# A change to a kernel

A Trainium2 kernel in raw Bass. Each change is traced through the code before it is run; then its result is given, and at the end why.

## The inputs

From the reference program:

~~~python
D_MODEL = 1024
BATCH = 1
SEQ = 512
DEPTH = 2
GRID_W = 64
CTX_LEN = 256
HEAD_DIM = 128
A_Q_HEADS = 4
A_KV_HEADS = 2
B_Q_HEADS = 4
B_KV_HEADS = 2
A_GROUP = A_Q_HEADS // A_KV_HEADS
B_GROUP = B_Q_HEADS // B_KV_HEADS
A_QW = A_Q_HEADS * HEAD_DIM
A_KVW = A_KV_HEADS * HEAD_DIM
B_QW = B_Q_HEADS * HEAD_DIM
B_KVW = B_KV_HEADS * HEAD_DIM
ATTN_SECTIONS = (A_QW, A_KVW, A_KVW, B_QW, B_KVW, B_KVW)
ATTN_IN = A_QW + 2 * A_KVW + B_QW + 2 * B_KVW
ATTN_MIX = A_QW + B_QW
ATTN_SCALE = HEAD_DIM ** -0.5
Q_BLOCK = 128
WINDOW = 128
ROPE_THETA = 10000.0
ROPE_AXIS_DIM = HEAD_DIM // 2
GLA_HEADS = 4
GLA_KEY_DIM = D_MODEL // 2
GLA_VAL_DIM = D_MODEL
GLA_DK = GLA_KEY_DIM // GLA_HEADS
GLA_DV = GLA_VAL_DIM // GLA_HEADS
GLA_IN = 2 * GLA_KEY_DIM + 2 * GLA_VAL_DIM
GLA_GATE_RANK = 16
GLA_GATE_NORM = 16.0
GLA_CHUNK = 64
D_FF = 2816
CONV_W = 3
N_ATTN_LAYERS = (DEPTH + 1) // 2
N_GLA_LAYERS = DEPTH // 2
DEEPNORM_ALPHA = (2 * DEPTH) ** 0.25
EPS = 1e-6
def setup_inputs(seed: int = 0) -> dict:
    key = jax.random.key(seed)
    ks = jax.random.split(key, 23)
    def nrm(k, shape, scale):
        return jax.random.normal(k, shape, jnp.float32) * scale
    d, f = D_MODEL, D_FF
    na, ng = N_ATTN_LAYERS, N_GLA_LAYERS
    return {
        'x': nrm(ks[0], (BATCH, SEQ, d), 1.0),
        'c': nrm(ks[1], (BATCH, d), 1.0),
        'ctx': nrm(ks[2], (BATCH, CTX_LEN, d), 1.0),
        'c_ctx': nrm(ks[3], (d,), 1.0),
        'ada_w': nrm(ks[4], (DEPTH, d, 6 * d), 0.5 * d ** -0.5),
        'ada_b': nrm(ks[5], (DEPTH, 6 * d), 0.01),
        'ln_g': 1.0 + nrm(ks[6], (DEPTH, 2, d), 0.02),
        'ln_b': nrm(ks[7], (DEPTH, 2, d), 0.02),
        'ffn_w_up': nrm(ks[8], (DEPTH, d, 2 * f), d ** -0.5),
        'ffn_conv_w': nrm(ks[9], (DEPTH, CONV_W, 2 * f), CONV_W ** -0.5),
        'ffn_conv_b': nrm(ks[10], (DEPTH, 2 * f), 0.01),
        'ffn_w_down': nrm(ks[11], (DEPTH, f, d), DEEPNORM_BETA * f ** -0.5),
        'attn_w_in': nrm(ks[12], (na, d, ATTN_IN), d ** -0.5),
        'attn_q_norm': 1.0 + nrm(ks[13], (na, HEAD_DIM), 0.02),
        'attn_k_norm': 1.0 + nrm(ks[14], (na, HEAD_DIM), 0.02),
        'attn_sink': nrm(ks[15], (na, B_Q_HEADS), 0.5),
        'attn_w_out': nrm(ks[16], (na, ATTN_MIX, d), DEEPNORM_BETA * ATTN_MIX ** -0.5),
        'gla_w_in': nrm(ks[17], (ng, d, GLA_IN), d ** -0.5),
        'gla_w_a1': nrm(ks[18], (ng, 2, d, GLA_GATE_RANK), d ** -0.5),
        'gla_w_a2': nrm(ks[19], (ng, 2, GLA_GATE_RANK, GLA_KEY_DIM), GLA_GATE_RANK ** -0.5),
        'gla_b_a': 1.0 + nrm(ks[20], (ng, 2, GLA_KEY_DIM), 0.5),
        'gla_head_norm': 1.0 + nrm(ks[21], (ng, GLA_DV), 0.02),
        'gla_w_out': nrm(ks[22], (ng, GLA_VAL_DIM, d), DEEPNORM_BETA * GLA_VAL_DIM ** -0.5),
    }
def setup_inputs(seed=0):
    import zlib
    import numpy as np
    out = dict(_drawn_inputs(seed))
    spreads = {}
    factors = {'ctx': 4.134,
     'c_ctx': 3.07,
     'ada_b': 8.0,
     'ffn_conv_b': 25.443,
     'attn_q_norm': 8.0,
     'attn_k_norm': 8.0,
     'attn_sink': 64.0,
     'gla_w_a1': 3.751,
     'gla_w_a2': 3.864,
     'gla_b_a': 3.005,
     'gla_head_norm': 46.752}
    for name, (base, spread) in spreads.items():
        noise = np.random.default_rng([zlib.crc32(name.encode()), seed]).standard_normal(out[name].shape)
        drawn = base * np.exp(spread * noise) if base else spread * noise
        out[name] = jnp.asarray(drawn.astype(out[name].dtype))
    for name, factor in factors.items():
        out[name] = (out[name] * factor).astype(out[name].dtype)
    return out
~~~

## The kernel

This version passes the check below. Parts that the changes do not touch are left out, as marked.

~~~python
from contextlib import ExitStack, nullcontext
import concourse.bass as bass
from concourse import mybir
FP32 = mybir.dt.float32
FP32R = mybir.dt.float32r
ALU = mybir.AluOpType
ACT = mybir.ActivationFunctionType
AX = mybir.AxisListType
P = 128
D_MODEL = 1024
KT = D_MODEL // P
LAT = 512
CTX = 256
TOK = LAT + CTX
GRID_W = 64
HEAD_DIM = 128
# ... lines 17 to 20 left out
FT = D_FF // P
FF_GROUPS = (8, 8, 6)
CONV_W = 3
GLA_HEADS = 4
GLA_RANK = 16
GLA_CHUNK = 128
GLA_LEVELS = 7
# ... lines 28 to 34 left out
N_ATTN_IN = 16
S_ATTN_OUT = N_ATTN_IN
# ... lines 37 to 45 stand in the diff
ADA_TILES = 48
SH1, SC1, G1, SH2, SC2, G2 = range(0, ADA_TILES, KT)
PAIR_AFTER = (3, 4, 6, 7, 9, 10, 12, 13, 14)
FIRST_PAIRS = [(first + 2 * m) // 2 for m in range(KT // 2) for first in (SH1, SC1)]
# ... lines 50 to 52 left out
VEC = {}
# ... lines 54 to 60 left out
        self.engine, self.sem, self.n, self.extra = engine, sem, 0, 0
# ... lines 62 to 72 left out
def trunk(nc, x_in, vec_in, rep_in, slabs_in, first_in, ada_in, rope_in, band_in, eye_in, a2_in, level_in, out):
    ctx = ExitStack()
    with ctx:
# ... lines 76 to 86 left out
        x_hi = place("x_hi", [KT, TOK], FP32R)
        x_lo = place("x_lo", [KT, TOK], FP32R)
# ... lines 89 to 91 left out
        raw_at = top[0]
# ... lines 93 to 114 left out
        def scratch(at, *shapes, dtype=FP32):
            got = []
            for name, shape in shapes:
                size = 4
                for n in shape:
                    size *= n
                got.append(nc.alloc_sbuf_tensor_at(name, [P, *shape], dtype, offset=at))
                at += (size + 31) // 32 * 32
            assert at <= nc.sbuf_usable_end, (shapes, at, nc.sbuf_usable_end)
            return got, at
# ... lines 125 to 136 left out
        [junk_f], _ = scratch(free_at + 7 * 4 * TOK, ("junk_f", [KT * P]))
        [gla_v, cum], _ = scratch(hid_at, ("gla_v", [TOK // P, 8 * P]), ("cum", [2, GLA_HEADS, TOK]))
        [a2, restart], _ = scratch(ada_at, ("a2", [2, GLA_HEADS * P]), ("restart", [TOK]))
        [gla_g], _ = scratch(ada_at, ("gla_g", [KT, LAT]))
        [gla_k, gla_q], gla_at = scratch(free_at, ("gla_k", [GLA_HEADS, TOK]), ("gla_q", [GLA_HEADS, LAT]))
        [soft], _ = scratch(gla_at, ("soft", [2, TOK]))
# ... lines 143 to 160 stand in the diff
                 "hid_ready", "act_seq", "dve_seq", "pool_seq", "out_done", "ssq_done", "squared", "normed",
                 "roped", "rope_p", "v_turned", "v_copied", "score_done", "shift_done", "exp_done",
# ... lines 163 to 169 stand in the diff
                 "var_done", "std2", "less_mean", "mean_done", "rms_done", "spread", "r_done", "squared_h",
                 "added", "sink_done", "key_r"]
        sem = {n: ctx.enter_context(nc.semaphore(n)) for n in names}
# ... lines 173 to 185 left out
        def square(h):
            return square_a[:, h % 3, :]
# ... lines 188 to 194 stand in the diff
            return h_res[:, 4 * z + c, LAT:TOK]
        def ada_bank(tile):
            return pm[2 + tile % 4 // 2][:, 512 * (tile % 2):512 * (tile % 2) + 2]
        def spread_r(a, b):
            return pm[2][:, a:b]
        def spread_m(a, b):
# ... lines 201 to 208 stand in the diff
            m = 1 << b
            v = (cum[:, z, h, 0:LAT] if src is None else src).rearrange("p (n t) -> p n t", t=2 * m)
            mid = m - 1 if z == 0 else m
            return v[:, :, 0:m], v[:, :, m:2 * m], v[:, :, mid:mid + 1].to_broadcast([P, LAT // (2 * m), m])
        def chunks(v):
            return v.rearrange("p (n t) -> p n t", t=GLA_CHUNK)
        @block.sync
        def _(sp):
# ... lines 217 to 297 left out
            sp.wait_ge(sem["gram_done"], LEVELS * GLA_HEADS)
# ... lines 299 to 309 left out
        def _(pe):
            def slab(base, i, u, hi, lo, tokens, tiles=KT, ready=None, value=0):
                s = base + u + i * 4
                slot, out_p = (base + u) % 2, pm[(base + u) % 2]
                pe.wait_ge(sem["split_lo"], s + 1)
                if not (isinstance(s, int) and s < 2):
                    pe.wait_ge(sem["psum_free"], s - 1)
                for k in range(tiles):
                    if ready is not None:
                        pe.wait_ge(ready, value + k + 1)
                    ks = slice(k * P, (k + 1) * P)
                    for w, x in ((w_hi, hi), (w_hi, lo), (w_lo, hi)):
                        for a, b in HALVES if tokens == TOK else HALVES[:1]:
                            last = pe.matmul(out_p[:, a:b], w[slot][:, ks], x[:, k, a:b],
                                             start=(k == 0 and w is w_hi and x is hi),
                                             stop=(k == tiles - 1 and w is w_lo))
                last.then_inc(sem["slab_done"], 1)
# ... lines 327 to 333 left out
                            pe.wait_ge(sem["psum_free"], base)
# ... lines 335 to 398 left out
            pe.wait_ge(sem["psum_free"], N_ATTN_IN)
# ... lines 400 to 479 left out
                pe.wait_ge(sem["psum_free"], s - 1)
# ... lines 481 to 484 left out
                pe.wait_ge(sem["psum_free"], s)
# ... lines 486 to 509 left out
            def logits(j):
                z, h = j // GLA_HEADS, j % GLA_HEADS
                if j == 0:
                    pe.wait_ge(sem["low_done"], 1)
                    pe.wait_ge(sem["a2_in"], 16)
                    pe.wait_ge(sem["h_ready"], 2 * KT)
                if j >= 2:
                    pe.wait_ge(sem["ld_done"], j - 1)
                for a, b in HALVES:
                    last = pe.matmul(pm[2 + j % 2][:, a:b], a2[0:2 * GLA_RANK, z, h * P:(h + 1) * P],
# ... lines 520 to 547 stand in the diff
                pe.wait_ge(sem["k_done"], q + 1)
                if q >= 1:
                    pe.wait_ge(sem["k_copied"], q)
                for j, c in enumerate(SCAN[q % 2]):
                    last = pe.transpose(pm[2][:, j * P:(j + 1) * P], k_out[:, c * P:(c + 1) * P], eye[:, :])
                last.then_inc(sem["k_turned"], 1)
            def chunk_states(q):
                h = q // 2
                pe.wait_ge(sem["k_copied"], q + 1)
                if q >= 1:
                    pe.wait_ge(sem["s_done"], 5 * q)
                if h >= 1:
                    pe.wait_ge(sem["o_scaled"], 2 * h)
                for j, c in enumerate(SCAN[q % 2]):
                    last = pe.matmul(state_sum(j), k_tok[:, j, :], gla_v[:, c, 2 * h * P:2 * (h + 1) * P],
                                     start=True, stop=True)
                last.then_inc(sem["s_prod"], 1)
            def gram(h, lv):
                n = LEVELS * h + lv
# ... lines 567 to 580 stand in the diff
                    pe.wait_ge(sem["level_used"], LEVELS * (h + 1))
                    pe.wait_ge(sem["q_done"], h + 1)
                    pe.wait_ge(sem["s_done"], 10 * (h + 1))
                for piece in pieces:
                    vt = piece // 2
                    v0 = (2 * h + vt) * P
                    for c in (2 * (piece % 2), 2 * (piece % 2) + 1):
                        dst = pm[3][:, 512 * vt + c * P:512 * vt + (c + 1) * P]
                        cs = slice(c * P, (c + 1) * P)
# ... lines 590 to 592 left out
                if 3 in pieces:
                    last.then_inc(sem["o_done"], 1)
            def head_sums(h):
                pe.wait_ge(sem["o_sq"], 2 * (h + 1))
                for t in range(LAT // P):
                    for vt in range(2):
                        last = pe.matmul(pm[1][:, 512 + t:513 + t], o_buf[:, vt, t * P:(t + 1) * P], ones[:, 0:1],
                                         start=(vt == 0), stop=(vt == 1))
                last.then_inc(sem["o_ssq"], 1)
# ... lines 602 to 605 left out
                last.then_inc(sem["o_spread"], 1)
# ... lines 607 to 625 stand in the diff
                if k == 3:
                    head_sums(GLA_HEADS - 1)
                if k == 6:
                    head_spread(GLA_HEADS - 1)
            first_slabs(S_GLA_OUT, o_hi2, o_lo2, LAT, [(k, sem["o_ready"], k + 1) for k in range(KT)],
# ... lines 631 to 637 left out
        def _(act):
            order = Order(act, sem["act_seq"])
            def split(s, slot):
                act.wait_ge(raw_in[slot % 4], 16 * (s // 4 + 1) if isinstance(s, int) else s)
                act.activation(w_hi[slot % 2][:, :], raw[slot % 4][:, :], ACT.Copy).then_inc(sem["split_hi"], 1)
            def step(base, i, u, evacuate, first=False):
                s = base + u + 4 * i
                act.wait_ge(sem["slab_done"], s + 1)
                if first:
                    evacuate(s, i, u, pm[(base + u) % 2])
                nxt = base + u + 2
                if not (isinstance(s, int) and s + 2 >= N_SLABS):
                    act.wait_ge(raw_in[nxt % 4], 16 * (nxt // 4 + 1) + 16 * i)
                    act.activation(w_hi[nxt % 2][:, :], raw[nxt % 4][:, :], ACT.Copy).then_inc(sem["split_hi"], 1)
                if not first:
                    evacuate(s, i, u, pm[(base + u) % 2])
# ... lines 654 to 661 left out
            def modulate(n, first, tokens, scale, shift):
                act.wait_ge(sem["x_ready"], first + n - 3)
                for c, (a, b) in enumerate(HALVES if tokens == TOK else HALVES[:1]):
                    last = act.activation(mod_t[:, n % 4, a:b], h_res[:, n, a:b], ACT.Identity,
                                          bias=shift[:, n, c:c + 1], scale=scale[:, n, c:c + 1])
# ... lines 667 to 670 left out
            for n in range(KT):
# ... lines 672 to 675 left out
                for c, (a, b) in enumerate(HALVES):
                    last = act.activation(mod_t[:, n % 4, a:b], h_res[:, n, a:b], ACT.Identity,
                                          bias=mods[:, 0, SH1 + n, c:c + 1], scale=mods[:, 0, SC1 + n, c:c + 1])
# ... lines 679 to 681 left out
                act.activation(qkv[:, s, :], src[:, 0:TOK], ACT.Copy).then_inc(sem["psum_free"], 1)
# ... lines 683 to 734 left out
                    last.then_inc(sem["psum_free"], 1)
# ... lines 736 to 749 left out
            def norm_phase(c, tokens):
# ... lines 751 to 753 left out
                if c == 3:
                    for n in range(KT):
                        act.wait_ge(sem["centred"], KT * c + n + 1)
                        act.activation(h_res[:, n, 0:tokens], h_res[:, n, 0:tokens], ACT.Identity, bias=col("ln_b", KT * c + n),
                                       scale=col("ln_g", KT * c + n)).then_inc(sem["h_ready"], 1)
# ... lines 759 to 767 left out
            def ffn(base, layer, tokens):
                s0 = base
                done = FT * layer
                for g, tiles in enumerate(FF_GROUPS):
                    with act.Fori(0, tiles // 2) as i:
                        for u in range(4):
                            def evacuate(s, i, u, src):
                                j = sum(FF_GROUPS[:g]) + 2 * i + u // 2
                                tile = j + FT * (u % 2)
                                pair = done + 2 * i + u // 2
                                acc = (acc_g, acc_v)[u % 2]
                                act.wait_ge(sem["acc_free"], pair + 1)
                                act.activation(acc[:, 0:tokens], src[:, 0:tokens], ACT.Identity,
                                               bias=vec[:, bass.ds(VEC["conv_b"] + 2 * FT * layer + tile, 1)],
                                               scale=vec[:, bass.ds(VEC["conv_w"] + 2 * FT * (CONV_W * layer + 1) + tile, 1)]
                                               ).then_inc(sem["lin_done"], 1)
                                if u % 2 == 1:
                                    act.wait_ge(sem["psum_free"], s)
                                    act.activation(acc_g[:, 0:tokens], acc_g[:, 0:tokens], ACT.Silu).then_inc(
                                        sem["silu_done"], 1)
                                    act.wait_ge(sem["acc_free"], pair + 2)
                                    act.activation(hid_hi[:, bass.ds(2 * i + u // 2, 1), 0:tokens],
                                                   hid_f[:, 0:tokens].rearrange("p (a b) -> p a b", a=1), ACT.Copy).then_inc(sem["hid_split"], 1)
# ... lines 791 to 797 left out
            def take_low(s, i, u, src):
                act.activation(low[0:2 * GLA_RANK, :], src[0:2 * GLA_RANK, 0:TOK], ACT.Copy).then_inc(sem["psum_free"], 1)
                act.wait_ge(sem["psum_free"], s + 1)
                act.sem_inc(sem["low_done"], 1)
            def take_key(s, i, u, src):
                act.activation(gla_k[:, u - 1, :], src[:, 0:TOK], ACT.Copy).then_inc(sem["psum_free"], 1)
            def softplus(h):
                both_ways = (2 * h, 2 * h + 1)
                for j in both_ways:
                    act.wait_ge(sem["logit_done"], j + 1)
                    if j >= 2:
                        act.wait_ge(sem["ld_done"], j - 1)
                    act.activation(soft[:, j % 2, :], pm[2 + j % 2][:, 0:TOK], ACT.Abs, bias=col("b_a", j)).then_inc(
                        sem["abs_done"], 1)
                for j in both_ways:
                    act.wait_ge(sem["abs_done"], j + 1)
                    order.mark(act.activation(soft[:, j % 2, :], soft[:, j % 2, :], ACT.Exp, scale=-1.0))
# ... lines 815 to 824 stand in the diff
                    act.wait_ge(sem["v_turned"], TOK // P + u - 1 + 4 * i)
                    act.activation(v_turn[:, u % 2, :], src[:, 0:TOK], ACT.Copy).then_inc(sem["psum_free"], 1)
                def copy_value(u):
                    act.wait_ge(sem["v_turned"], TOK // P + u + 1 + 4 * i)
                    act.activation(gla_v[:, :, bass.ds(4 * P * i + u * P, P)],
# ... lines 830 to 863 stand in the diff
                    act.wait_ge(sem["split_lo"], S_GLA_OUT)
                else:
                    act.wait_ge(sem["s_prod"], q)
# ... lines 867 to 875 stand in the diff
                if h >= 1:
                    act.wait_ge(sem["level_used"], n)
                if h >= 2:
                    act.wait_ge(sem["o_done"], h - 1)
                act.activation(pairs[:, h % 2, :], level_bank(n), ACT.Copy, scale=2.0).then_inc(sem["level_used"], 1)
            def square_output(h):
                act.wait_ge(sem["o_done"], h + 1)
                if h >= 1:
                    act.wait_ge(sem["o_ready"], 2 * h)
                for vt in range(2):
                    act.activation(o_buf[:, vt, :], pm[3][:, 512 * vt:512 * (vt + 1)], ACT.Square).then_inc(sem["o_sq"], 1)
            def output_std(h):
                act.wait_ge(sem["o_ssq"], h + 1)
                act.activation(small[:, 2, 0:4], pm[1][:, 512:516], ACT.Sqrt, bias=col("eps"), scale=1.0 / (2 * P)).then_inc(
                    sem["o_std"], 1)
            def copy_rms(h):
                act.wait_ge(sem["o_spread"], h + 1)
                if h >= 1:
                    act.wait_ge(sem["o_scaled"], 2 * h)
                act.activation(o_r[:, :], pm[1][:, 512:1024], ACT.Copy).then_inc(sem["o_r_copied"], 1)
            def finish_head(h):
                for vt in range(2):
                    act.wait_ge(sem["o_gated"], 2 * h + vt + 1)
# ... lines 899 to 922 stand in the diff
                if h >= 1:
                    finish_head(h - 1)
            square_output(GLA_HEADS - 1)
            output_std(GLA_HEADS - 1)
            copy_rms(GLA_HEADS - 1)
            finish_head(GLA_HEADS - 1)
# ... lines 929 to 933 left out
        def _(dve):
            order = Order(dve, sem["dve_seq"])
            def rest(s, nxt, i=0):
                dve.wait_ge(sem["split_hi"], s + 1)
                dve.tensor_tensor(w_lo[nxt % 2][:, :], raw[nxt % 4][:, :], w_hi[nxt % 2][:, :].bitcast(FP32),
                                  ALU.subtract).then_inc(sem["split_lo"], 1)
            def step(base, i, u, evacuate=None, first=False):
                s = base + u + 4 * i
                if first:
                    evacuate(s, i, u, pm[(base + u) % 2])
                if not (isinstance(s, int) and s + 2 >= N_SLABS):
                    rest(s + 2, base + u + 2)
                if evacuate is not None and not first:
                    evacuate(s, i, u, pm[(base + u) % 2])
# ... lines 948 to 960 left out
            def take_pair(tile, src):
                got = mods[:, :, :, :].rearrange("p l n c -> p (l n) c")[:, bass.ds(tile, 2), :]
                bias = col("ada_b", tile, 2).unsqueeze(2).to_broadcast([P, 2, 2])
# ... lines 964 to 1009 left out
                dve.wait_ge(sem["psum_free"], h + 1)
# ... lines 1011 to 1102 left out
                    dve.wait_ge(sem["psum_free"], s + 1)
# ... lines 1104 to 1209 left out
                                last.then_inc(sem["psum_free"], 1)
                                if u % 2 == 1:
                                    dve.wait_ge(sem["psum_free"], s + 1)
# ... lines 1213 to 1236 left out
            def decays(j):
                z, h = j // GLA_HEADS, j % GLA_HEADS
                dve.wait_ge(sem["abs_done"], j + 1)
                if j >= 1:
                    dve.wait_ge(sem["ld_done"], j)
                order.mark(dve.tensor_scalar(clipped[:, :], pm[2 + j % 2][:, 0:TOK], col("b_a", j), 0.0, ALU.add, ALU.min))
                order.wait()
                dve.wait_ge(sem["log_done"], j + 1)
                order.mark(dve.tensor_tensor(clipped[:, :], clipped[:, :], soft[:, j % 2, :], ALU.subtract))
                order.wait()
                order.mark(dve.tensor_tensor_scan(cum[:, z, h, :], restart[:, :], clipped[:, :], 0.0, ALU.mult, ALU.add))
                order.wait()
                last = dve.tensor_copy(chunk_sum[:, z, h, :].unsqueeze(2), chunks(cum[:, z, h, :])[:, :, P - 1:P])
                if z == 1:
                    order.mark(last)
                    order.wait()
# ... lines 1253 to 1291 stand in the diff
                if h >= 1:
                    dve.wait_ge(sem["o_done"], h)
                for j in range(5):
                    n = 5 * q + j
                    dst, src = state(z, STATE[z][j]), state_sum(j)
                    if j == 0:
                        dve.tensor_copy(dst, src).then_inc(sem["s_done"], 1)
                    else:
                        dve.wait_ge(sem["s_done"], n)
# ... lines 1301 to 1311 stand in the diff
            def scale_output(h):
                dve.wait_ge(sem["o_r_copied"], h + 1)
                for vt in range(2):
                    dve.scalar_tensor_tensor(o_buf[:, vt, :], pm[3][:, 512 * vt:512 * (vt + 1)], col("head_norm", vt),
                                             o_r[:, :], ALU.mult, ALU.mult).then_inc(sem["o_scaled"], 1)
            def output_low(h):
                for vt in range(2):
# ... lines 1319 to 1345 stand in the diff
            output_rms(GLA_HEADS - 1)
            scale_output(GLA_HEADS - 1)
            output_low(GLA_HEADS - 1)
            fuse(2)
            residual_phase(S_GLA_OUT, LAT, ALPHA, norm=2)
# ... lines 1351 to 1354 left out
        def _(pool):
            order = Order(pool, sem["pool_seq"])
            def low_part(first, tokens):
                for n in range(KT):
                    pool.wait_ge(sem["x_hi_done"], first + n + 1)
                    pool.tensor_tensor(x_lo[:, n, 0:tokens], mod_t[:, n % 4, 0:tokens], x_hi[:, n, 0:tokens].bitcast(FP32),
                                       ALU.subtract).then_inc(sem["x_ready"], 1)
            for s in range(N_ATTN_IN):
                if s < 6:
                    pool.wait_ge(sem["psum_free"], s + 1)
                    if s >= 3:
                        pool.wait_ge(sem["ssq_done"], s - 2)
                    pool.tensor_tensor(square(s), qkv[:, s, :], qkv[:, s, :], ALU.mult).then_inc(sem["squared"], 1)
# ... lines 1368 to 1379 left out
            sums_phase(1, TOK)
            low_part(2 * KT, TOK)
# ... lines 1382 to 1388 stand in the diff
                    last = pool.tensor_tensor(q_in[z][:, :], q_in[z][:, :], gla_q[:, h, :], ALU.mult)
                last.then_inc(sem["q_done"], 1)
            def gate_output(h):
                for vt in range(2):
                    pool.wait_ge(sem["o_scaled"], 2 * h + vt + 1)
                    pool.tensor_tensor(o_buf[:, vt, :], o_buf[:, vt, :], gla_g[:, 2 * h + vt, :], ALU.mult).then_inc(
# ... lines 1395 to 1418 stand in the diff
            pool.wait_ge(sem["o_ready"], KT)
# ... lines 1420 to 1423 left out
def _units():
    heads = [("b", h) for h in range(N_HEADS)] + [("a", h) for h in range(N_HEADS)]
    for group, h in heads:
        kv = h // (N_HEADS // N_KV)
        for q0 in (0, P, LAT, 2 * P, 3 * P, LAT + P):
            band = None
            if q0 >= LAT:
                keys = [(LAT, TOK)]
            elif group == "a":
                keys = [(0, LAT), (LAT, TOK)]
            else:
                lo, hi = max(q0 - P, 0), min(q0 + 2 * P, LAT)
                keys = [(lo, hi), (LAT, TOK)]
                band = ([(0, 0)] if lo < q0 else []) + ([(hi - P - lo, 2 * P)] if hi > q0 + P else [])
            spans, at = [], 0
            for a, b in keys:
                while a < b:
                    n = min(b - a, 512 - at % 512)
                    spans.append((at, a, a + n))
                    at, a = at + n, a + n
# ... lines 1444 to 1448 left out
def _slabs(attn_w_in, attn_w_out, gla_w_in, gla_w_a1, gla_w_out, ffn_w_up, ffn_w_down):
    import numpy as np
    def cut(w, n, rows=None):
        w = w[:, n * P:(n + 1) * P] if rows is None else w[rows[0] * P:rows[1] * P, n * P:(n + 1) * P]
        full = np.zeros((KT * P, P), w.dtype)
        full[:w.shape[0], :w.shape[1]] = w
        return full.reshape(KT, P, P).transpose(1, 0, 2).reshape(P, KT * P)
    def ffn(layer):
        got, first = [], 0
        for tiles in FF_GROUPS:
            for j in range(first, first + tiles):
                got += [cut(ffn_w_up[layer], j), cut(ffn_w_up[layer], FT + j)]
            got += [cut(ffn_w_down[layer], n, (first, first + tiles)) for n in range(KT)]
            first += tiles
# ... lines 1463 to 1469 stand in the diff
    return a.reshape(-1, P).T
def kernel(x, c, ctx, c_ctx, ada_w, ada_b, ln_g, ln_b, ffn_w_up, ffn_conv_w, ffn_conv_b, ffn_w_down,
           attn_w_in, attn_q_norm, attn_k_norm, attn_sink, attn_w_out,
           gla_w_in, gla_w_a1, gla_w_a2, gla_b_a, gla_head_norm, gla_w_out):
# ... lines 1474 to 1481 left out
    got = run_bass_kernel_spmd(nc, [arrays], core_ids=[0]).results[0]["out"]
    return np.ascontiguousarray(np.asarray(got).transpose(2, 1, 0).reshape(1, LAT, D_MODEL))
def build(nc, arrays):
    args = [nc.dram_tensor(n, a.shape, mybir.dt.from_np(a.dtype), kind="ExternalInput").ap() for n, a in arrays.items()]
    args.append(nc.dram_tensor("out", [P, KT, LAT], FP32, kind="ExternalOutput").ap())
    trunk(nc, *args)
def _arrays(np, x, c, ctx, c_ctx, ada_w, ada_b, ln_g, ln_b, ffn_w_up, ffn_conv_w, ffn_conv_b, ffn_w_down,
# ... lines 1489 to 1495 left out
        _columns(gla_b_a), _columns(gla_head_norm), np.full((P, 1), EPS, np.float32)], axis=1)
# ... lines 1497 to 1511 left out
    first, second = np.arange(P)[:, None], np.arange(P)[None, :]
    level = []
# ... lines 1514 to 1520 stand in the diff
        "first_ada": first_ada, "ada": ada, "rope": rope, "band": band, "eye": np.eye(P), "a2": a2,
        "level": np.stack(level, axis=1)}
    return {n: np.ascontiguousarray(a, dtype=np.float32) for n, a in out.items()}
~~~

## The check

Each version is built for the chip and then run in the instruction-level simulator with its race detector on. The run must end, and the outputs must be finite and agree with the reference within bounds. A version can fail by a data race, a semaphore race, a deadlock, NaN or inf, wrong values, a read of memory that it has not written, or a refusal by the build. The simulator fills memory that was never written with NaN and refuses most reads of bytes that still belong to an earlier tile.

## Change 1, to the kernel above

~~~diff
--- before.py
+++ after.py
@@ -37,9 +37,10 @@
 S_FFN0 = S_ATTN_OUT + KT
 N_FFN = 2 * FT + KT * len(FF_GROUPS)
 S_GLA = S_FFN0 + N_FFN
-N_GLA_ALL = 1 + 4 + 8
-N_GLA_LAT = 4 + 8
-S_GLA_OUT = S_GLA + N_GLA_ALL + N_GLA_LAT
+S_GLA_Q = S_GLA + 1 + GLA_HEADS
+S_GLA_V = S_GLA_Q + GLA_HEADS
+S_GLA_G = S_GLA_V + KT
+S_GLA_OUT = S_GLA_G + KT
 S_FFN1 = S_GLA_OUT + KT
 S_LAST_UP = S_FFN0 + 2 * (FF_GROUPS[0] + FF_GROUPS[1]) + 2 * KT
 N_SLABS = S_FFN1 + N_FFN
@@ -143,18 +144,18 @@
         [clipped, low], _ = scratch(cond_rep_at, ("clipped", [TOK]), ("low", [TOK]))
         [v_turn], _ = scratch(gla_at, ("v_turn", [2, TOK]))
         [k_out], k_out_end = scratch(cond_rep_at, ("k_out", [TOK]))
-        level = nc.alloc_sbuf_tensor_at("level", [P, 2 * GLA_LEVELS, P], mybir.dt.uint8, offset=k_out_end)
-        [q_in0], q_in_end = scratch(k_out_end + 2 * GLA_LEVELS * P, ("q_in0", [LAT]))
+        level = nc.alloc_sbuf_tensor_at("level", [P, GLA_LEVELS, P], mybir.dt.uint8, offset=k_out_end)
+        [q_in0], q_in_end = scratch(k_out_end + GLA_LEVELS * P, ("q_in0", [LAT]))
         assert q_in_end <= cond_rep_at + 8 * KT * P
         [q_in1, o_buf], _ = scratch(gla_at, ("q_in1", [LAT]), ("o_buf", [2, LAT]))
         q_in = [q_in0, q_in1]
-        both_b = nc.alloc_sbuf_tensor_at("both_b", [P, 2, LAT], FP32, offset=raw_at + 3 * 4 * KT * P)
+        sides2 = nc.alloc_sbuf_tensor_at("sides2", [P, 2, LAT], FP32, offset=raw_at + 3 * 4 * KT * P)
         k_tok = nc.alloc_sbuf_tensor_at("k_tok", [P, 5, P], FP32, offset=raw_at)
-        [level_f], _ = scratch(gla_at, ("level_f", [2 * GLA_LEVELS, P]))
+        [level_f], _ = scratch(gla_at, ("level_f", [GLA_LEVELS, P]))
         [chunk_sum, decay], _ = scratch(sums_at, ("chunk_sum", [2, GLA_HEADS, 6]), ("decay", [2, GLA_HEADS, 6]))
         [o_hi2, o_lo2], at = scratch(x_at, ("o_hi2", [KT, LAT]), ("o_lo2", [KT, LAT]), dtype=FP32R)
-        [pairs, fade, both_a, o_r], _ = scratch(
-            at, ("pairs", [2, LAT]), ("fade", [4, LAT]), ("both_a", [1, LAT]), ("o_r", [LAT]))
+        [pairs, sides0, sides1, o_r], _ = scratch(
+            at, ("pairs", [2, LAT]), ("sides0", [2, LAT]), ("sides1", [2, LAT]), ("o_r", [LAT]))
         pm = [ctx.enter_context(nc.psum_tensor(f"pm{j}", [P, 1024], FP32)) for j in range(4)]
         names = ["split_hi", "split_lo", "slab_done", "psum_free", "ada_done", "ada_taken", "rep_in", "rep_done", "rep_spread",
                  "vec_in", "const_in", "cond_done", "ones_done", "x_ready",
@@ -163,7 +164,7 @@
                  "probs_done", "turned", "turn_copied", "pv_done", "pv_copied", "o_hi", "residual", "summed",
                  "stat_done", "h_ready", "mod_f", "x_hi_done", "centred", "std_done", "lin_done", "silu_done",
                  "acc_free", "hid_split", "a2_in", "level_in", "level_done", "low_done", "logit_done",
-                 "abs_done", "log_done", "ld_done", "diff_done", "fade_done", "both_done", "gram_done",
+                 "abs_done", "log_done", "ld_done", "diff_done", "fade_done", "sides_done", "gram_done",
                  "level_used", "q_diff", "q_exp", "q_done", "k_diff", "k_exp", "k_done", "k_turned",
                  "k_copied", "s_prod", "s_done", "decay_done", "o_done", "o_sq", "o_ssq", "o_spread",
                  "o_r_copied", "o_std", "o_rms", "o_scaled", "o_gated", "o_hi_done", "o_ready", "exp_sink",
@@ -188,7 +189,7 @@
         def col(name, k=0, n=1):
             return vec[:, bass.ds(VEC[name] + k, n)]
         HALVES = ((0, LAT), (LAT, TOK))
-        LEVELS = 1 + 2 * GLA_LEVELS
+        LEVELS = 1 + GLA_LEVELS
         SCAN = ((4, 5, 0, 1, 2), (5, 4, 3, 2, 1))
         STATE = ((3, 0, 1, 2, 3), (0, 3, 2, 1, 0))
         def state(z, c):
@@ -201,8 +202,8 @@
             return pm[3][:, a:b]
         def state_sum(j):
             return (pm[1][:, 256 * j:256 * (j + 1)] if j < 4 else pm[3][:, 0:256])
-        def both(m):
-            return both_a[:, 0, :] if m % 3 == 2 else both_b[:, m % 3, :]
+        def sides(m):
+            return (sides0, sides1, sides2)[m % 3]
         def level_bank(n):
             return pm[0][:, 512 * (n % 2):512 * (n % 2) + LAT]
         def segments(b, z, h, src=None):
@@ -520,28 +521,28 @@
                                      low[0:2 * GLA_RANK, a:b], start=True, stop=True)
                 last.then_inc(sem["logit_done"], 1)
             first_slabs(S_GLA, x_hi, x_lo, TOK, modulated(2))
-            for n in range(GLA_HEADS):
+            for n in range(2 * GLA_HEADS):
                 if n >= 1:
-                    slab(S_GLA, 0, n + 1, x_hi, x_lo, TOK)
-                logits(2 * n)
-                logits(2 * n + 1)
-            s_v = S_GLA + 1 + GLA_HEADS
+                    slab(S_GLA, 0, n + 1, x_hi, x_lo, TOK if n < GLA_HEADS else LAT)
+                if n % 2 == 0:
+                    logits(n)
+                    logits(n + 1)
             with pe.Fori(0, 2) as i:
                 def turn_v(u):
-                    pe.wait_ge(sem["psum_free"], s_v + u + 1 + 4 * i)
+                    pe.wait_ge(sem["psum_free"], S_GLA_V + u + 1 + 4 * i)
                     pe.wait_ge(sem["v_copied"], TOK // P + u - 1 + 4 * i)
                     for t in range(TOK // P):
                         last = pe.transpose(pm[2 + u % 2][:, t * P:(t + 1) * P], v_turn[:, u % 2, t * P:(t + 1) * P],
                                             eye[:, :])
                     last.then_inc(sem["v_turned"], 1)
                 for u in range(4):
-                    slab(s_v, i, u, x_hi, x_lo, TOK)
+                    slab(S_GLA_V, i, u, x_hi, x_lo, TOK)
                     if u >= 1:
                         turn_v(u - 1)
                 turn_v(3)
-            with pe.Fori(0, 3) as i:
+            with pe.Fori(0, 2) as i:
                 for u in range(4):
-                    slab(S_GLA + N_GLA_ALL, i, u, x_hi, x_lo, LAT)
+                    slab(S_GLA_G, i, u, x_hi, x_lo, LAT)
             pe.wait_ge(sem["psum_free"], S_GLA_OUT)
             pe.wait_ge(sem["v_copied"], TOK // P + 8)
             def turn_keys(q):
@@ -567,14 +568,14 @@
                 if n >= 2:
                     pe.wait_ge(sem["level_used"], n - 1)
                 if lv > 0:
-                    m = (LEVELS - 1) * h + lv - 1
-                    pe.wait_ge(sem["both_done"], m + 1)
-                    lhs, rhs = both(m), both(m)
+                    m = GLA_LEVELS * h + lv - 1
+                    pe.wait_ge(sem["sides_done"], m + 1)
+                    keys, queries = sides(m)[:, 0, :], sides(m)[:, 1, :]
                 else:
-                    lhs, rhs = gla_k[:, h, :], gla_q[:, h, :]
+                    keys, queries = gla_k[:, h, :], gla_q[:, h, :]
                 for c in range(4):
                     cs = slice(c * P, (c + 1) * P)
-                    last = pe.matmul(level_bank(n)[:, cs], lhs[:, cs], rhs[:, cs], start=True, stop=True)
+                    last = pe.matmul(level_bank(n)[:, cs], keys[:, cs], queries[:, cs], start=True, stop=True)
                 last.then_inc(sem["gram_done"], 1)
             def head_output(h, pieces=range(4)):
                 if 0 in pieces:
@@ -607,19 +608,19 @@
             for h in range(GLA_HEADS):
                 for lv in range(LEVELS):
                     gram(h, lv)
-                    if h >= 1 and lv in (1, 2, 3, 4):
-                        head_output(h - 1, (lv - 1,))
+                    if h >= 1 and lv in (1, 2):
+                        head_output(h - 1, (2 * lv - 2, 2 * lv - 1))
+                    if lv == 3:
+                        turn_keys(2 * h)
+                    if h >= 1 and lv == 4:
+                        head_sums(h - 1)
                     if lv == 5:
-                        turn_keys(2 * h)
-                    if h >= 1 and lv == 7:
-                        head_sums(h - 1)
-                    if h >= 1 and lv == 8:
+                        chunk_states(2 * h)
+                    if h >= 1 and lv == 5:
                         head_spread(h - 1)
-                    if lv == 10:
-                        chunk_states(2 * h)
-                    if lv == 11:
+                    if lv == 6:
                         turn_keys(2 * h + 1)
-                    if lv == 13:
+                    if lv == 7:
                         chunk_states(2 * h + 1)
             head_output(GLA_HEADS - 1)
             def last_head(k):
@@ -815,10 +816,13 @@
                 order.wait()
                 for j in both_ways:
                     act.activation(soft[:, j % 2, :], soft[:, j % 2, :], ACT.Ln, bias=1.0).then_inc(sem["log_done"], 1)
+            def take_query(s, i, u, src):
+                act.activation(gla_q[:, u - 1 - GLA_HEADS, :], src[:, 0:LAT], ACT.Copy, scale=P ** -0.5).then_inc(sem["psum_free"], 1)
             step(S_GLA, 0, 0, take_low)
-            for n in range(GLA_HEADS):
-                step(S_GLA, 0, n + 1, take_key)
-                softplus(n)
+            for n in range(2 * GLA_HEADS):
+                step(S_GLA, 0, n + 1, take_key if n < GLA_HEADS else take_query)
+                if n % 2 == 0:
+                    softplus(n // 2)
             act.wait_ge(sem["ld_done"], 2 * GLA_HEADS)
             with act.Fori(0, 2) as i:
                 def take_value(s, i, u, src):
@@ -830,34 +834,37 @@
                                    pm[2 + u % 2][:, 0:TOK].rearrange("p (a b) -> p a b", b=P), ACT.Copy).then_inc(
                         sem["v_copied"], 1)
                 for u in range(4):
-                    step(S_GLA + 1 + GLA_HEADS, i, u, take_value)
+                    step(S_GLA_V, i, u, take_value)
                     if u >= 1:
                         copy_value(u - 1)
                 copy_value(3)
-            def take_query(s, i, u, src):
-                act.activation(gla_q[:, u, :], src[:, 0:LAT], ACT.Copy, scale=P ** -0.5).then_inc(sem["psum_free"], 1)
             def take_gate(s, i, u, src):
                 act.activation(gla_g[:, bass.ds(4 * i + u, 1), :], src[:, 0:LAT].rearrange("p (a b) -> p a b", a=1),
                                ACT.Silu).then_inc(sem["psum_free"], 1)
-            for u in range(4):
-                step(S_GLA + N_GLA_ALL, 0, u, take_query)
             with act.Fori(0, 2) as i:
                 for u in range(4):
-                    step(S_GLA + N_GLA_ALL + 4, i, u, take_gate)
+                    step(S_GLA_G, i, u, take_gate)
             INV = 1.0 / 16.0
             act.activation(decay[:, :, :, :].rearrange("p a b c -> p (a b c)"),
                            chunk_sum[:, :, :, :].rearrange("p a b c -> p (a b c)"), ACT.Exp, scale=INV).then_inc(
                 sem["decay_done"], 1)
+            act.wait_ge(sem["decay_done"], 1)
+            act.activation(chunk_sum[:, :, :, :].rearrange("p a b c -> p (a b c)"),
+                           chunk_sum[:, :, :, :].rearrange("p a b c -> p (a b c)"), ACT.Copy, scale=INV).then_inc(
+                sem["decay_done"], 1)
+            act.wait_ge(sem["decay_done"], 2)
             act.wait_ge(sem["slab_done"], S_GLA_OUT)
             def key_decay(q):
                 h = q // 2
+                if q >= 1:
+                    act.wait_ge(sem["k_turned"], q)
                 if q % 2 == 0:
-                    act.wait_ge(sem["k_diff"], h + 1)
-                    src = k_out[:, :]
+                    for c in SCAN[0]:
+                        cs = slice(c * P, (c + 1) * P)
+                        last = act.activation(k_out[:, cs], cum[:, 0, h, cs], ACT.Exp, bias=chunk_sum[:, 0, h, c:c + 1], scale=-INV)
                 else:
-                    act.wait_ge(sem["k_turned"], q)
-                    src = cum[:, 1, h, :]
-                act.activation(k_out[:, :], src, ACT.Exp, scale=INV).then_inc(sem["k_exp"], 1)
+                    last = act.activation(k_out[:, P:TOK], cum[:, 1, h, P:TOK], ACT.Exp, scale=INV)
+                last.then_inc(sem["k_exp"], 1)
             def copy_keys(q):
                 act.wait_ge(sem["k_turned"], q + 1)
                 if q == 0:
@@ -867,9 +874,13 @@
                 act.activation(k_tok[:, :, :], pm[2][:, 0:5 * P].rearrange("p (a b) -> p a b", b=P), ACT.Copy).then_inc(
                     sem["k_copied"], 1)
             def query_decay(h):
-                act.wait_ge(sem["q_diff"], h + 1)
+                if h >= 1:
+                    act.wait_ge(sem["o_done"], h)
                 act.activation(q_in[0][:, :], cum[:, 0, h, 0:LAT], ACT.Exp, scale=INV)
-                act.activation(q_in[1][:, :], q_in[1][:, :], ACT.Exp, scale=INV).then_inc(sem["q_exp"], 1)
+                for c in range(4):
+                    cs = slice(c * P, (c + 1) * P)
+                    last = act.activation(q_in[1][:, cs], cum[:, 1, h, cs], ACT.Exp, bias=chunk_sum[:, 1, h, c:c + 1], scale=-INV)
+                last.then_inc(sem["q_exp"], 1)
             def diagonal(h):
                 n = LEVELS * h
                 act.wait_ge(sem["gram_done"], n + 1)
@@ -899,24 +910,25 @@
                     act.activation(o_hi2[:, 2 * h + vt, :], o_buf[:, vt, :], ACT.Copy).then_inc(sem["o_hi_done"], 1)
             key_decay(0)
             for h in range(GLA_HEADS):
-                for lv in range(LEVELS - 1):
-                    m = (LEVELS - 1) * h + lv
+                for b in range(GLA_LEVELS):
+                    m = GLA_LEVELS * h + b
                     act.wait_ge(sem["diff_done"], m + 1)
-                    act.activation(fade[:, m % 4, :], fade[:, m % 4, :], ACT.Exp, scale=INV).then_inc(sem["fade_done"], 1)
-                    if lv == 1:
+                    act.activation(sides(m)[:, :, :], sides(m)[:, :, :], ACT.Exp, scale=INV).then_inc(sem["fade_done"], 1)
+                    if b == 0:
                         diagonal(h)
-                    if h >= 1 and lv == 6:
-                        square_output(h - 1)
-                    if lv == 7:
+                    if b == 3:
+                        if h >= 1:
+                            square_output(h - 1)
                         copy_keys(2 * h)
+                    if b == 4:
                         key_decay(2 * h + 1)
-                    if h >= 1 and lv == 8:
-                        output_std(h - 1)
-                    if h >= 1 and lv == 9:
-                        copy_rms(h - 1)
-                    if lv == 10:
+                        if h >= 1:
+                            output_std(h - 1)
+                    if b == 5:
+                        if h >= 1:
+                            copy_rms(h - 1)
                         query_decay(h)
-                    if lv == 12:
+                    if b == 6:
                         copy_keys(2 * h + 1)
                 if h + 1 < GLA_HEADS:
                     key_decay(2 * h + 2)
@@ -1253,39 +1265,44 @@
                     last = dve.tensor_tensor(cum[:, z, h, :], cum[:, z, h, :], clipped[:, :], ALU.subtract)
                 last.then_inc(sem["ld_done"], 1)
             step(S_GLA, 0, 0)
-            for n in range(GLA_HEADS):
+            for n in range(2 * GLA_HEADS):
                 step(S_GLA, 0, n + 1)
-                decays(2 * n)
-                decays(2 * n + 1)
+                if n % 2 == 0:
+                    decays(n)
+                    decays(n + 1)
             with dve.Fori(0, 2) as i:
                 for u in range(4):
-                    step(S_GLA + 1 + GLA_HEADS, i, u)
-            with dve.Fori(0, 3) as i:
+                    step(S_GLA_V, i, u)
+            with dve.Fori(0, 2) as i:
                 for u in range(4):
-                    step(S_GLA + N_GLA_ALL, i, u)
+                    step(S_GLA_G, i, u)
             dve.wait_ge(sem["psum_free"], S_GLA_OUT)
             dve.wait_ge(sem["v_copied"], TOK // P + 8)
-            dve.wait_ge(sem["decay_done"], 1)
+            dve.wait_ge(sem["decay_done"], 2)
             dve.wait_ge(sem["level_in"], 16)
             dve.tensor_copy(level[:, :, :], level_f[:, :, :]).then_inc(sem["level_done"], 1)
             dve.wait_ge(sem["level_done"], 1)
-            def totals(z, h, n):
-                return chunk_sum[:, z, h, 0:n].unsqueeze(2).to_broadcast([P, n, P])
             def level_diff(m):
-                if m >= GLA_HEADS * (LEVELS - 1):
+                if m >= GLA_HEADS * GLA_LEVELS:
                     return
-                h, lv = m // (LEVELS - 1), m % (LEVELS - 1)
-                if m >= 4:
-                    dve.wait_ge(sem["both_done"], m - 3)
-                left, right, mid = segments(lv // 2, lv % 2, h)
-                to_left, to_right, _ = segments(lv // 2, lv % 2, h, fade[:, m % 4, :])
-                dve.tensor_tensor(to_left, mid, left, ALU.subtract)
-                dve.tensor_tensor(to_right, right, mid, ALU.subtract).then_inc(sem["diff_done"], 1)
-            def key_diff(h):
-                if h >= 1:
-                    dve.wait_ge(sem["k_turned"], 2 * h)
-                dve.tensor_tensor(chunks(k_out[:, :]), totals(0, h, 6), chunks(cum[:, 0, h, :]), ALU.subtract).then_inc(
-                    sem["k_diff"], 1)
+                h, b = m // GLA_LEVELS, m % GLA_LEVELS
+                if m >= 3:
+                    dve.wait_ge(sem["gram_done"], LEVELS * ((m - 3) // GLA_LEVELS) + (m - 3) % GLA_LEVELS + 2)
+                for z in range(2):
+                    left, right, mid = segments(b, z, h)
+                    to_left, _, _ = segments(b, z, h, sides(m)[:, z, :])
+                    _, to_right, _ = segments(b, z, h, sides(m)[:, 1 - z, :])
+                    dve.tensor_tensor(to_left, mid, left, ALU.subtract)
+                    last = dve.tensor_tensor(to_right, right, mid, ALU.subtract)
+                last.then_inc(sem["diff_done"], 1)
+            def level_sides(m):
+                if m >= GLA_HEADS * GLA_LEVELS:
+                    return
+                h = m // GLA_LEVELS
+                dve.wait_ge(sem["fade_done"], m + 1)
+                dve.tensor_tensor(sides(m)[:, 0, :], sides(m)[:, 0, :], gla_k[:, h, 0:LAT], ALU.mult)
+                dve.tensor_tensor(sides(m)[:, 1, :], sides(m)[:, 1, :], gla_q[:, h, :], ALU.mult).then_inc(
+                    sem["sides_done"], 1)
             def scan(q):
                 h, z = q // 2, q % 2
                 dve.wait_ge(sem["s_prod"], q + 1)
@@ -1301,11 +1318,6 @@
                         c = SCAN[z][j]
                         dve.scalar_tensor_tensor(dst, state(z, STATE[z][j - 1]), decay[:, z, h, c:c + 1], src,
                                                  ALU.mult, ALU.add).then_inc(sem["s_done"], 1)
-            def query_diff(h):
-                if h >= 1:
-                    dve.wait_ge(sem["o_done"], h)
-                dve.tensor_tensor(chunks(q_in[1][:, :]), totals(1, h, 4), chunks(cum[:, 1, h, 0:LAT]), ALU.subtract).then_inc(
-                    sem["q_diff"], 1)
             def output_rms(h):
                 dve.wait_ge(sem["o_std"], h + 1)
                 dve.reciprocal(small[:, 3, 0:4], small[:, 2, 0:4]).then_inc(sem["o_rms"], 1)
@@ -1319,27 +1331,25 @@
                     dve.wait_ge(sem["o_hi_done"], 2 * h + vt + 1)
                     dve.tensor_tensor(o_lo2[:, 2 * h + vt, :], o_buf[:, vt, :], o_hi2[:, 2 * h + vt, :].bitcast(FP32),
                                       ALU.subtract).then_inc(sem["o_ready"], 1)
-            key_diff(0)
-            for m in range(3):
+            for m in range(2):
                 level_diff(m)
+            level_sides(0)
             for h in range(GLA_HEADS):
-                for lv in range(LEVELS - 1):
-                    level_diff((LEVELS - 1) * h + lv + 3)
-                    n = LEVELS * h + lv + 1
+                for b in range(GLA_LEVELS):
+                    m = GLA_LEVELS * h + b
+                    level_diff(m + 2)
+                    level_sides(m + 1)
+                    n = LEVELS * h + b + 1
                     dve.wait_ge(sem["gram_done"], n + 1)
                     dve.wait_ge(sem["level_used"], n)
-                    dve.copy_predicated(chunks(pairs[:, h % 2, :]), level[:, lv, :].unsqueeze(1).to_broadcast([P, 4, P]),
+                    dve.copy_predicated(chunks(pairs[:, h % 2, :]), level[:, b, :].unsqueeze(1).to_broadcast([P, 4, P]),
                                         chunks(level_bank(n))).then_inc(sem["level_used"], 1)
-                    if h >= 1 and lv == 7:
+                    if h >= 1 and b == 4:
                         output_rms(h - 1)
-                    if h >= 1 and lv == 9:
+                    if h >= 1 and b == 5:
                         scale_output(h - 1)
-                    if lv == 8:
-                        query_diff(h)
-                    if lv == 11:
+                    if b == 6:
                         scan(2 * h)
-                    if lv == 12 and h + 1 < GLA_HEADS:
-                        key_diff(h + 1)
                 scan(2 * h + 1)
                 if h >= 1:
                     output_low(h - 1)
@@ -1382,7 +1392,9 @@
             pool.wait_ge(sem["psum_free"], S_GLA_OUT)
             def fade_keys(q):
                 pool.wait_ge(sem["k_exp"], q + 1)
-                pool.tensor_tensor(k_out[:, :], k_out[:, :], gla_k[:, q // 2, :], ALU.mult).then_inc(sem["k_done"], 1)
+                for a, b in ((0, 3 * P), (LAT, TOK)) if q % 2 == 0 else ((P, TOK),):
+                    last = pool.tensor_tensor(k_out[:, a:b], k_out[:, a:b], gla_k[:, q // 2, a:b], ALU.mult)
+                last.then_inc(sem["k_done"], 1)
             def fade_queries(h):
                 pool.wait_ge(sem["q_exp"], h + 1)
                 for z in range(2):
@@ -1395,24 +1407,10 @@
                         sem["o_gated"], 1)
             fade_keys(0)
             for h in range(GLA_HEADS):
-                for lv in range(LEVELS - 1):
-                    b, z = lv // 2, lv % 2
-                    m = (LEVELS - 1) * h + lv
-                    pool.wait_ge(sem["fade_done"], m + 1)
-                    if m >= 3:
-                        pool.wait_ge(sem["gram_done"], LEVELS * ((m - 3) // (LEVELS - 1)) + (m - 3) % (LEVELS - 1) + 2)
-                    sides = (gla_k, gla_q) if z == 0 else (gla_q, gla_k)
-                    for side in range(2):
-                        last = pool.tensor_tensor(segments(b, z, h, both(m))[side],
-                                                  segments(b, z, h, fade[:, m % 4, :])[side],
-                                                  segments(b, z, h, sides[side][:, h, 0:LAT])[side], ALU.mult)
-                    last.then_inc(sem["both_done"], 1)
-                    if lv == 8:
-                        fade_keys(2 * h + 1)
-                    if h >= 1 and lv == 10:
-                        gate_output(h - 1)
-                    if lv == 12:
-                        fade_queries(h)
+                fade_keys(2 * h + 1)
+                if h >= 1:
+                    gate_output(h - 1)
+                fade_queries(h)
                 if h + 1 < GLA_HEADS:
                     fade_keys(2 * h + 2)
             gate_output(GLA_HEADS - 1)
@@ -1463,7 +1461,7 @@
         return got
     got = [cut(attn_w_in[0], n) for n in ATTN_COLS] + [cut(attn_w_out[0], n) for n in range(KT)] + ffn(0)
     rank = np.concatenate([gla_w_a1[0, 0], gla_w_a1[0, 1]], axis=1)
-    got += [cut(rank, 0)] + [cut(gla_w_in[0], n) for n in (*range(4, 16), *range(0, 4), *range(16, 24))]
+    got += [cut(rank, 0)] + [cut(gla_w_in[0], n) for n in (*range(4, 8), *range(0, 4), *range(8, 24))]
     got += [cut(gla_w_out[0], n) for n in range(KT)] + ffn(1)
     return np.stack(got)
 def _columns(a):
@@ -1514,7 +1512,7 @@
     for b in range(GLA_LEVELS):
         m = 1 << b
         pair = (first // (2 * m) == second // (2 * m)) & (first // m != second // m)
-        level += [pair & (first < second), pair & (first > second)]
+        level.append(pair)
     out = {
         "x": tokens.T.reshape(KT, P, TOK).transpose(1, 0, 2), "vec": vec, "cond_rep": cond_rep,
         "slabs": _slabs(attn_w_in, attn_w_out, gla_w_in, gla_w_a1, gla_w_out, ffn_w_up, ffn_w_down),
~~~

### Trace

1. Hunks in order.
- Constants: `S_GLA_Q/V/G` replace `N_GLA_ALL/LAT`.
- Allocation: `level` and `level_f` halve, `sides2` takes the place of `both_b`, `sides0/1` replace `fade` and `both_a`.
- Names: `both_done` becomes `sides_done`.
- `LEVELS` drops from 15 to 8, and `sides(m)` rotates over 3.
- PE: queries follow keys in `slab`, `gram` takes two operands, the head loop is re-timed.
- ACT: `take_query` moves earlier, `chunk_sum` is rescaled, `key_decay`/`query_decay` use a bias, the loop is re-timed.
- DVE: `level_diff` is rewritten, `level_sides` appears, `key_diff`/`query_diff` go, the loop is re-timed.
- Pool: only `fade_keys`, `fade_queries` and `gate_output` remain.
- Host: slab order and masks.

2. Slab counts. S_GLA = 24 + 68 = 92, so S_GLA_Q = 97, S_GLA_V = 101, S_GLA_G = 109, S_GLA_OUT = 117; the old sum was 92 + 13 + 12 = 117. The host order is rank, 4..7 (keys), 0..3 (queries), 8..23. `take_query` indexes `u - 1 - GLA_HEADS`, which for u = 5..8 gives 0..3. On even n = 0, 2, 4, 6, `logits(n)` and `logits(n + 1)` cover 0..7 and `softplus(n // 2)` covers 0..3. Counts agree.

3. Does the earlier `gla_q` write hit live bytes? `gla_k` takes 12288 bytes from `free_at`, `gla_q` the next 8192, and `soft` begins at 20480. `junk_f` at 21504 overlaps `soft`, not `gla_q`. Other tenants of `free_at` are on left-out lines, so this is not settled further.

4. Space. `pairs`, two `sides` and `o_r` take 4096 + 8192 + 2048 = 14336 bytes against 16384 before. `sides2` is 4096 bytes, one raw slot. Nothing grows.

5. Algebra of the merged levels. For z = 0, left goes to `sides[:, 0]` (keys) and right to `sides[:, 1]` (queries). For z = 1, `1 - z` = 0 puts right into keys and left into queries. Each half of both planes is therefore written once, so the whole-tile Exp reads no unwritten bytes. The key-by-query product over a pair block holds forward for first < second and reverse for first > second, and the mask `pair` selects both. The values are sound.

6. Is `sides(m)` reused too soon? For m = 3, `level_diff` waits for gram_done 0 + 0 + 2 = 2, which is gram n = 1, the reader of `sides(0)`. For m = 10 it waits 8*1 + 0 + 2 = 10, which is gram n = 9, the reader of m = 7. Exp waits `diff_done` m + 1, the multiply waits `fade_done` m + 1, and PE waits `sides_done` m + 1. Each hand-over is covered.

7. Decays. `decay` is made from the unscaled `chunk_sum`; ACT waits `decay_done` 1, rescales in place, then waits 2 before any bias read. `k_out` for even q is written on chunks 4, 5, 0, 1, 2 and multiplied on (0, 3P) and (LAT, TOK), the same chunks. Odd q uses P..TOK, chunks 1..5, and `SCAN[1]` is 5..1. Nothing unwritten is read. Reuse of `k_out` waits `k_turned` q.

8. Head 0 on every queue.
- PE lv 3: `turn_keys(0)` needs `k_done` 1 from Pool's first `fade_keys`.
- ACT b = 3: `copy_keys(0)`; b = 4: `key_decay(1)`.
- PE lv 5: `chunk_states(0)` needs `k_copied` 1, with no waits for q >= 1 or h >= 1.
- PE lv 6: `turn_keys(1)`; ACT b = 6: `copy_keys(1)` needs `s_prod` 1.
- DVE b = 6: `scan(0)` follows gram_done 8; PE lv 7: `chunk_states(1)` then gets `s_done` 5.
- DVE: `scan(1)` brings `s_done` to 10.
Head 0 completes.

9. Head 1 on PE. lv 1 and 2 run `head_output(0, ...)`, needing `level_used` 8, `q_done` 1 and `s_done` 10, all supplied. `o_done` becomes 1, so ACT at b = 3 squares and raises `o_sq` to 2. lv 3 runs `turn_keys(2)`, and lv 4 `head_sums(0)` raises `o_ssq` to 1. ACT b = 4 runs `output_std(0)`, DVE b = 4 `output_rms(0)`.

10. Now lv 5, h = 1. PE issues in this order: `gram(1, 5)`, then `if lv == 5: chunk_states(2 * h)`, then `if h >= 1 and lv == 5: head_spread(h - 1)`. Does `chunk_states(2)` need anything from that later `head_spread(0)`? With q = 2 its h is 1, so `pe.wait_ge(sem["o_scaled"], 2 * h)` waits for 2, since `state_sum(4)` lies in `pm[3]` and the others in `pm[1]`.

11. Who raises `o_scaled`? `scale_output(0)` on DVE adds the two, after `dve.wait_ge(sem["o_r_copied"], 1)`. `o_r_copied` comes from `copy_rms(0)`, after `act.wait_ge(sem["o_spread"], 1)`. `o_spread` comes from `last.then_inc(sem["o_spread"], 1)` at the end of `head_spread(0)`. That stands behind the blocked wait on the same PE queue. The Trainium skill's TensorE page lets only LDWEIGHTS be pulled ahead; MATMULs stay in program order, so `head_spread` cannot overtake.

12. Could `o_scaled` already be 2? Head 0's loop calls `scale_output` only under `h >= 1`, and the final call is for head 3. No other printed line increments it. The cycle closes: PE waits for DVE, DVE for ACT, ACT for PE. Previously spread was at lv 8 and chunk states at lv 10, so the wait could be met. The others starve too: ACT sits in `copy_rms(0)` at m = 12, so `fade_done` 14 never comes and DVE's `level_sides(13)` stops before it even reaches `scale_output`.

13. Remaining place: `sp` waits `gram_done` 32, while `chunk_states(7)` now follows the last gram on PE and reads `k_tok` in raw slot 0. Whether a later load of slot 0 waits for `s_prod` is on left-out lines. It would matter only at head 3, never reached.

14. Masks and DMA: `level` is stacked to [P, 7, P], matching `level_f`. The load line is left out. `copy_predicated` indexes b = 0..6, in range.

15. Weighing: steps 10 to 12 give a circular wait certain on every schedule, at head 1, before the possible slot 0 overlap of step 13. Steps 2 to 9 produced no earlier fault. The forecast is that the run stops with PE, ACT and DVE waiting on one another.

Verdict before the run: it deadlocks (chance of passing: 3 in 100).

### Result

The version deadlocked.

~~~text
DeadlockException: Deadlock detected!
simulate(): machine quiescent with 61 timeline(s) still parked — deadlock:
  core 0 I-12013: parked on SemWait { wait: SyncWait { sync_type: semaphore, id: 156, ant_name: Some("fade_done"), wait_mode: sem_ge_imm, wait_value: Some(14), wait_reg: None }, receive_overhead_ns: 7 }
  core 0 I-13212: parked on SemWait { wait: SyncWait { sync_type: semaphore, id: 178, ant_name: Some("o_scaled"), wait_mode: sem_ge_imm, wait_value: Some(1), wait_reg: None }, receive_overhead_ns: 35 }
[cut]
~~~

## Trying a fix

Steps 10 to 12 found this cycle. `fade_done` 14 is DVE's `level_sides(13)`; `o_scaled` 1 is Pool's `gate_output(0)`. The message is cut before PE. Because `scale_output` follows the lv 6 gram, `chunk_states(2 * h)` must follow it too. Step 13's slot 0 wait is likely missing.

~~~diff
--- before.py
+++ after.py
@@ -298,4 +298,5 @@
                 slab_load(4 * 29 + u, u)
             sp.wait_ge(sem["gram_done"], LEVELS * GLA_HEADS)
+            sp.wait_ge(sem["s_prod"], 2 * GLA_HEADS)
             slab_load(4 * 29 + 3, 3)
             sp.wait_ge(sem["s_prod"], 2 * GLA_HEADS)
@@ -615,10 +616,9 @@
                     if h >= 1 and lv == 4:
                         head_sums(h - 1)
-                    if lv == 5:
-                        chunk_states(2 * h)
                     if h >= 1 and lv == 5:
                         head_spread(h - 1)
                     if lv == 6:
                         turn_keys(2 * h + 1)
+                        chunk_states(2 * h)
                     if lv == 7:
                         chunk_states(2 * h + 1)
~~~

PE now issues spread at lv 5 and gram lv 6 before waiting for `o_scaled`, so ACT's `copy_rms` and DVE's b = 5 `scale_output` can both run. `copy_keys(2 * h + 1)` gets `s_prod` at lv 6, and lv 7 gets `s_done` after gram 7. The `sp` wait for `s_prod` 8 protects `k_tok`, and no printed wait makes that count depend on later loads. Left-out loads, earlier tenants of `gla_q` and numerical values remain the risks. Chance of passing: 83 in 100.

The patched version passed the check.

The pass confirms that moving `chunk_states(2 * h)` breaks the circular wait; the patched version was not run on a chip. The move is the cure; the added wait orders more than it needs. Those matmuls lose their place beside the lv 5 work, head 0's included, which had no `o_scaled` wait. The try was wrong that a wait for slot 0 was likely missing and that the added wait protects `k_tok`. The patch's own context lines show `sp.wait_ge(sem["s_prod"], 2 * GLA_HEADS)` already standing right after `slab_load(4 * 29 + 3, 3)`. So the added wait newly holds back only that load, into slot 3, where `sides2` lies and not `k_tok`. The wait on `gram_done` 32 already covers the reads of `sides2` by the grams.

## Why change 1 failed

From the code, a wait must not depend, directly or through other queues, on an instruction later in its own queue. The first kernel kept this: spread at lv 8, DVE's `scale_output` at lv 9 behind the lv 10 gram, and chunk states at lv 10 after that gram. A chip would hang too: the Trainium skill's hang page lists unsatisfiable semaphore waits as a cause.

The trace in hindsight. The forecast was right, and steps 10 to 12 decided it. It did not follow the second cycle: with spread merely placed first at lv 5, `chunk_states(2)` would still hold back the lv 6 gram, `gram_done` 15, for which DVE waits before `scale_output(0)`.

Steps 3, 13 and 14 left parts to unprinted lines. In the patched version `chunk_states(7)` still follows the last gram. The `s_prod` wait that was already in the kernel orders every load behind it after those reads of `k_tok`, so step 13's overlap cannot arise there. The loads `slab_load(4 * 29 + u, u)` stand before both waits; the range of `u` is not printed, and the added wait could not protect them.

To carry over. When a loop with several queues is compressed so that calls share an iteration, follow each cross-engine wait back to its producer, and check that neither that producer nor anything it needs stands later in the waiting queue.
